# A change to a kernel

A Trainium2 kernel in Tile. Each change is traced through the code before it is run; then its result is given, and at the end why.

## The inputs

From the reference program:

~~~python
D_MODEL = 1024
BATCH = 1
SEQ = 512
DEPTH = 1
HEAD_DIM = 64
N_DIFF_HEADS = (D_MODEL // 2) // (2 * HEAD_DIM)
N_DIL_HEADS = (D_MODEL // 2) // HEAD_DIM
DIFF_WIDTH = N_DIFF_HEADS * 2 * HEAD_DIM
DIL_WIDTH = N_DIL_HEADS * HEAD_DIM
MIX_WIDTH = DIFF_WIDTH + DIL_WIDTH
D_FF = 256 * ((8 * D_MODEL // 3 + 255) // 256)
DILATED_CONFIGS = ((128, 1), (512, 4), (2048, 16))
NUM_BUCKETS = 32
MAX_DISTANCE = 2048
N_BIAS_COLS = 2 * N_DIFF_HEADS + N_DIL_HEADS
Q_BLOCK = 128
EPS = 1e-6
kernel_name = 'hybrid_diffattn_dilated_macaron'
_drawn_inputs = setup_inputs
def setup_inputs(seed: int = 0) -> dict:
    key = jax.random.key(seed)
    ks = jax.random.split(key, 20)
    f32 = jnp.float32
    nrm = lambda k, shape, scale: jax.random.normal(k, shape, f32) * scale
    gain = lambda k, shape: 1.0 + 0.05 * jax.random.normal(k, shape, f32)
    return {
        'x': jax.random.normal(ks[0], (BATCH, SEQ, D_MODEL), f32),
        'ffn1_norm': gain(ks[1], (DEPTH, D_MODEL)),
        'ffn1_w_gate': nrm(ks[2], (DEPTH, D_MODEL, D_FF), D_MODEL ** -0.5),
        'ffn1_w_up': nrm(ks[3], (DEPTH, D_MODEL, D_FF), D_MODEL ** -0.5),
        'ffn1_w_down': nrm(ks[4], (DEPTH, D_FF, D_MODEL), D_FF ** -0.5),
        'mix_norm': gain(ks[5], (DEPTH, D_MODEL)),
        'w_in': nrm(ks[6], (DEPTH, D_MODEL, 3 * MIX_WIDTH), D_MODEL ** -0.5),
        'lambda_q1': nrm(ks[7], (DEPTH, HEAD_DIM), 0.1),
        'lambda_k1': nrm(ks[8], (DEPTH, HEAD_DIM), 0.1),
        'lambda_q2': nrm(ks[9], (DEPTH, HEAD_DIM), 0.1),
        'lambda_k2': nrm(ks[10], (DEPTH, HEAD_DIM), 0.1),
        'subln_gain': gain(ks[11], (DEPTH, 2 * HEAD_DIM)),
        'w_out': nrm(ks[12], (DEPTH, MIX_WIDTH, D_MODEL), MIX_WIDTH ** -0.5),
        'ffn2_norm': gain(ks[13], (DEPTH, D_MODEL)),
        'ffn2_w_gate': nrm(ks[14], (DEPTH, D_MODEL, D_FF), D_MODEL ** -0.5),
        'ffn2_w_up': nrm(ks[15], (DEPTH, D_MODEL, D_FF), D_MODEL ** -0.5),
        'ffn2_w_down': nrm(ks[16], (DEPTH, D_FF, D_MODEL), D_FF ** -0.5),
        'rel_bias': nrm(ks[17], (NUM_BUCKETS, N_BIAS_COLS), 0.3),
        'final_norm': gain(ks[18], (D_MODEL,)),
    }
def setup_inputs(seed=0):
    import zlib
    import numpy as np
    out = dict(_drawn_inputs(seed))
    spreads = {}
    factors = {'lambda_k1': 25.056,
     'lambda_q2': 27.944,
     'lambda_k2': 42.028,
     'ffn2_norm': 3.125,
     'lambda_q1': 8.0,
     'mix_norm': 3.91}
    for name, (base, spread) in spreads.items():
        noise = np.random.default_rng([zlib.crc32(name.encode()), seed]).standard_normal(out[name].shape)
        drawn = base * np.exp(spread * noise) if base else spread * noise
        out[name] = __import__('jax').numpy.asarray(drawn.astype(out[name].dtype))
    for name, factor in factors.items():
        out[name] = (out[name] * factor).astype(out[name].dtype)
    return out
~~~

## The kernel

This version passes the check below. Parts that the changes do not touch are left out, as marked.

~~~python
import heapq
import math
from contextlib import ExitStack
import numpy as np
import concourse.bacc as _bacc
import concourse.bass as bass
import concourse.tile as _tile
from concourse import mybir
from concourse._compat import with_exitstack
from concourse.bass_utils import run_bass_kernel_spmd as _run
from concourse.masks import make_identity
F32 = mybir.dt.float32
F32R = mybir.dt.float32r
I32 = mybir.dt.int32
AF = mybir.ActivationFunctionType
ALU = mybir.AluOpType
AX = mybir.AxisListType
P = 128
S = 512
D = 1024
FF = 2816
KD = D // P
JF = FF // P
HD = 64
NQ = S // P
EPS = 1e-6
LAM0 = 0.8 - 0.6 * math.exp(-0.3 * 0)
NB = 32
MAXD = 2048
RL = 640
BIG = 1.0e30
LAM_MAX = 1.0e30
WARM = 7
DIRECT = (0, 7)
EARLY = (5, 3)
PAIRED = (6, 4)
# ... lines 37 to 47 stand in the diff
PSUM = bass.MemoryType.PSUM
DRAM = bass.MemoryType.DRAM
OFF = [0, 128, 384, 768]
@with_exitstack
def tile_macaron(ctx: ExitStack, tc, xs, xT, wf, wgu1, wst1, wd1, wdg1, wqk, wv, wo, wgu2, wst2, wd2,
                 wdg2, lams, relb, onehot, addc, out):
    nc = tc.nc
    V, A, G, T = nc.vector, nc.scalar, nc.gpsimd, nc.tensor
    ctx.enter_context(tc.manual_schedule(engines={mybir.EngineType.PE}))
    cp = ctx.enter_context(tc.tile_pool(name="cp", bufs=1))
    sl = ctx.enter_context(tc.tile_pool(name="sl", bufs=1))
    tp = ctx.enter_context(tc.tile_pool(name="tp", bufs=2))
    wp = ctx.enter_context(tc.tile_pool(name="wp", bufs=3))
    sp = ctx.enter_context(tc.tile_pool(name="sp", bufs=4))
    pp = ctx.enter_context(tc.tile_pool(name="pp", bufs=4, space=PSUM))
    dp = ctx.enter_context(tc.tile_pool(name="dp", bufs=1, space=DRAM))
    def slot(i, nm, dt=F32):
        return sl.tile([P, S], dt, tag=f"slot{i}", name=nm)
    def mm_bank(nm):
        return pp.tile([P, S], F32, tag="mm", name=nm, bufs=4)
    cp.tile([P, 96], F32, tag="pad", name="pad")
    xh = [cp.tile([P, S], F32R, tag=f"xh{k}", name=f"xh{k}") for k in range(KD)]
    xl = [cp.tile([P, S], F32R, tag=f"xl{k}", name=f"xl{k}") for k in range(KD)]
    sq = cp.tile([P, S], F32, tag="sq", name="sq")
    ones_m = cp.tile([P, P], F32, tag="ones", name="ones_m")
    ident = cp.tile([P, P], F32, tag="ident", name="ident")
    x = [None] + [cp.tile([P, S], F32, tag=f"x{k}", name=f"x{k}")[:] for k in range(1, KD)]
    x0 = sp.tile([P, S + 4 * KD + 1], F32, tag="x0", name="x0", bufs=1)
    sm = x0[:, S:]
    x[0] = x0[:, :S]
    w_all = wp.tile([P, 6 * 1024 + ODD], F32R, tag="w", name="w", bufs=1)
    w_used = [0]
    def w_place(shift=0):
        o = w_used[0] % 3 * 1024 + shift
        w_used[0] += 1
        return w_all[:, o:o + 1024], w_all[:, 3072 + o:4096 + o]
    def load_w(src, nm, n=1024, shift=0):
        raw = wp.tile([P, 1024], F32, tag="raw", name=f"raw_{nm}")
        nc.sync.dma_start(raw[:, :n], src)
        return (raw, *w_place(shift))
# ... lines 88 to 90 left out
    def get_w(src, nm, n=1024, shift=0):
        raw, h, l = load_w(src, nm, n, shift)
        split_w(raw, h, l, 0, n)
        return h, l
    def mm3(po, wh, wl, mh, ml, first, last, on=False):
        T.matmul(po, wh, mh, start=first, stop=False, skip_group_check=on)
        T.matmul(po, wh, ml, start=False, stop=False, skip_group_check=on)
        T.matmul(po, wl, mh, start=False, stop=last, skip_group_check=on)
    def gain(norm, k):
        return sm[:, norm * KD + k:norm * KD + k + 1]
# ... lines 101 to 108 left out
    def early_x(nm):
        return ([slot(28 + k, f"eh{nm}{k}", F32R) for k in range(KD)],
                [slot(36 + k, f"el{nm}{k}", F32R) for k in range(KD)])
    def square_x(k):
        if k == 0:
            A.activation(sq[:], x[k], AF.Square)
        else:
            t = tp.tile([P, S], F32, tag="ob", name=f"sqt{k}")
            A.activation(t[:], x[k], AF.Square)
            G.tensor_tensor(sq[:], sq[:], t[:], op=ALU.add)
    def rsqrt_steps(v, n, nm):
# ... lines 120 to 122 left out
        def guess():
            V.tensor_single_scalar(yi[:], v.bitcast(I32), 1, op=ALU.logical_shift_right)
            V.tensor_scalar(yi[:], yi[:], -1.0, float(0x5F3759DF), op0=ALU.mult, op1=ALU.add)
        def newton():
            V.scalar_tensor_tensor(t[:], y, -0.5, y, op0=ALU.mult, op1=ALU.mult)
            V.tensor_tensor(t[:], t[:], v, op=ALU.mult)
            V.scalar_tensor_tensor(y, t[:], 1.5, y, op0=ALU.add, op1=ALU.mult)
# ... lines 130 to 135 left out
    def rstd(nm, res):
        def means():
            ps = pp.tile([P, S], F32, tag="s", name=f"st_{nm}", bufs=2)
            for i in range(NQ):
                T.matmul(ps[:, i:i + 1], sq[:, i * P:(i + 1) * P], ones_d[:, 0:1],
                         start=True, stop=True)
            v = sp.tile([P, NQ], F32, tag="nv", name=f"nv_{nm}")
            V.tensor_scalar_add(v[:], ps[:, :NQ], EPS)
            y = rsqrt_small(v[:], NQ, nm)
            col = res["col"] = sp.tile([P, NQ], F32, tag="rcol", name=f"rcol_{nm}")
            V.tensor_copy(col[:], y)
            dg = res["dg"] = tp.tile([P, S], F32, tag="ptb", name=f"dg_{nm}")
            for i in range(NQ):
                V.tensor_scalar_mul(dg[:, i * P:(i + 1) * P], ident[:], col[:, i:i + 1])
        def spread():
            pb = pp.tile([P, S], F32, tag="s", name=f"bc_{nm}", bufs=2)
            T.matmul(pb[:], ones_m[:], res["dg"][:], start=True, stop=True)
# ... lines 153 to 155 left out
    def ffn(wgu, wst, wd, wdg, n0, n1, norm, early, res, nm, hooks, ended, first=None,
            bias=None, last=None):
        eh, el = early
        ah, al, due = [None] * JF, [None] * JF, []
        nx, th, tl = [], [], []
        def activated(j, t):
            h = ah[j] = slot(j, f"ah{nm}{j}", F32R)
            l = al[j] = slot(JF + j, f"al{nm}{j}", F32R)
# ... lines 164 to 178 left out
        def normed_x(p):
            for k in (2 * p, 2 * p + 1):
                n = slot(8 + k, f"nx{nm}{k}")
# ... lines 182 to 186 left out
        def t_places():
            rows = [tp.tile([P, 5 * HS], F32R, tag=f"pr{p % 2}", name=f"tt{nm}{p}")
                    for p in range(4)]
            more = tp.tile([P, 12 * HS], F32R, tag="tx", name=f"tx{nm}", bufs=1)
            tl.extend(t[:, :4 * HS] for t in rows)
            th.extend(more[:, 4 * p * HS:4 * (p + 1) * HS] for p in range(3))
            th.append([t[:, 4 * HS:] for t in rows])
        def normed_t(p):
# ... lines 195 to 197 left out
            u0, u1 = slice(0, HS), slice(HS, S)
            V.tensor_tensor(t0[:, u0], t0[:, u0], t0[:, u1], op=ALU.subtract)
            V.tensor_tensor(t0[:, u1], t1[:, u1], t0[:, u1], op=ALU.subtract)
            V.scalar_tensor_tensor(t1[:, u1], t1[:, u1], -1.0, t0[:, u0],
                                   op0=ALU.mult, op1=ALU.subtract)
            V.scalar_tensor_tensor(t1[:, u0], t1[:, u1], -1.0, t1[:, u0],
                                   op0=ALU.mult, op1=ALU.subtract)
            for i, t in enumerate((t0, t1)):
                c = slice(i * S, (i + 1) * S)
                if p < 3:
                    A.copy(th[p][:, c], t[:])
                    V.tensor_tensor(tl[p][:, c], t[:], th[p][:, c].bitcast(F32), op=ALU.subtract)
                else:
                    for q, u in enumerate((u0, u1)):
                        h = th[p][2 * i + q]
                        A.copy(h, t[:, u])
                        V.tensor_tensor(tl[p][:, i * S + q * HS:i * S + (q + 1) * HS], t[:, u],
                                        h.bitcast(F32), op=ALU.subtract)
        def up(j):
            wh, wl = up_w[j]
            pu = ups[j] = pp.tile([P, S], F32, tag="t", name=f"pu{nm}{j}", bufs=2)
            for k in range(KD):
                o = k // 2 * P + k % 2 * 4 * P
                o = slice(o, o + P)
                mm3(pu[:], wh[:, o], wl[:, o], xh[k][:], xl[k][:], k == 0, k == KD - 1)
                yield k
        def up_weights(j):
            up_w[j] = get_w(wst[j - n1][1], f"su{nm}{j}")
        ups, up_w = {}, {}
        left, right = slice(0, HS), slice(HS, S)
# ... lines 228 to 245 stand in the diff
                return wdg[u[1], u[2]], wdg[u[1], u[2] + 1]
            return [wst[u[1] + i - n1][int(u[0] == "u")] for i in range(2)]
        def sum_slots(u):
            if u[0] == "d":
                return GROUP_SUMS[u[1]][u[2] // 2]
            if u == units[0]:
                return PAIR_SLOTS[0][:2]
            if u[1] == PLAIN + 8:
                return GROUP_SUMS[0][u[0] == "u"]
            o = 2 if u[0] == "g" else 4
            return PAIR_SLOTS[(u[1] - PLAIN) // 2 % 4][o:o + 2]
        sums, raws, second, made, half, g, hs = {}, {}, {}, {}, [], {}, {}
        def weight_sums(u):
            r0, r1 = rows(u)
            a11, a21, a22 = r0[:, :512], r1[:, :512], r1[:, 512:]
            sums[u] = []
            for i, (a, b) in enumerate(((a21, a22), (a11, a21))):
                t = slot(sum_slots(u)[i], f"s{2 * i + 1}{nm}{'_'.join(map(str, u))}")
                nc.sync.dma_start(t[:], a)
                nc.gpsimd.dma_start(t[:], b, accum_op=ALU.add)
# ... lines 266 to 272 stand in the diff
                raws[u].append(t)
# ... lines 274 to 280 stand in the diff
                    "s4": second.get(u)}[o[0]]
        def total(t):
            u, o = ops[t]
            r0 = raws[u][0]
            if o[0] == "s2":
                s2 = second[u] = tp.tile([P, S], F32, tag="ob", name=f"s2{nm}{t}")[:]
                V.tensor_tensor(s2, sums[u][0][:], r0[:, :512], op=ALU.add)
            else:
# ... lines 289 to 297 stand in the diff
                    h, l = w_place(ODD)
                    half.extend([(h[:, :512], l[:, :512]), (h[:, 512:], l[:, 512:])])
                    if t and ops[t - 1][1][0] == "p":
                        half.pop(0)
                made[t] = half.pop(0)
            A.copy(made[t][0], source(t))
        def low(t):
            h, l = made[t]
            V.tensor_tensor(l, source(t), h.bitcast(F32), op=ALU.subtract)
        def moving(u, block):
            if u[0] == "d":
                return [hs[PLAIN + 8 * u[1] + 2 * p][block] for p in range(4)]
            if block[0] == "b":
                k, c = int(block[1]) - 1, (left, right)[int(block[2]) - 1]
                return [(xh[2 * p + k][:, c], xl[2 * p + k][:, c]) for p in range(4)]
            i = ("t1", "t3", "t4", "t2").index(block)
            c = slice(i * HS, (i + 1) * HS)
            return [(th[p][i] if p == 3 else th[p][:, c], tl[p][:, c]) for p in range(4)]
        events, count = [], [0]
        def at(time, rank, f, *a):
            count[0] += 1
            heapq.heappush(events, (time, rank, count[0], f, a))
        def put(time, f, *a):
            at(time, 0, f, *a)
        def run(until):
            while events and events[0][0] <= until:
                _, _, _, f, a = heapq.heappop(events)
                f(*a)
        def add(o, a, b):
            V.tensor_tensor(o, a, b, op=ALU.add)
        def mul(o, a, b):
            V.tensor_tensor(o, a, b, op=ALU.mult)
        def less(o, a, b):
            V.tensor_tensor(o, a, b, op=ALU.subtract)
        def stt(o, a, f, b, op1):
# ... lines 333 to 338 stand in the diff
                po = mm_bank(f"pd{nm}{m}")
                for k in range(PLAIN):
                    c = slice(k * P, (k + 1) * P)
                    mm3(po[:], h[:, c], l[:, c], ah[k][:], al[k][:], k == 0, k == PLAIN - 1)
                put(starts[t + 1], stt, x[m], po[:], 0.5, x[m], ALU.add)
                return
            if t == begin[u]:
                made[u] = {}
                for b, tag in zip("wxyz", bank_tags(u)):
                    made[u][b] = pp.tile([P, S], F32, tag=tag, name=f"p{b}{u[0]}{nm}{t}",
                                         bufs=4 if tag == "mm" else 2)[:, :HS]
            banks = made[u]
            seeded = o[0] not in ("a11", "s3")
            for p, mv in enumerate(moving(u, o[2])):
                c = slice(p * P, (p + 1) * P)
                mm3(banks[o[1]], h[:, c], l[:, c], *mv, not seeded and p == 0, p == 3, seeded)
            if o[0] == "a11":
                put(starts[t + 1], A.copy, banks["x"], banks["w"])
            elif o[0] == "s2":
                put(starts[t + 1], A.copy, banks["y"], banks["x"])
            elif u[0] == "d":
# ... lines 360 to 367 stand in the diff
            j = u[1]
            pw, px, py, pz = (banks[b] for b in "wxyz")
            p7 = (sq if u[0] == "u" else res["bc"])[:, left]
            def silu(r, c, p, scale=1.0):
                if r not in g.setdefault(j, {}):
                    g[j][r] = tp.tile([P, S], F32, tag="ptb", name=f"g{r}{nm}{j}")
                A.activation(g[j][r][:, c], p, AF.Silu, scale=scale)
            def times_up(r, c):
                mul(g[j][r][:, c], ups[j + r][:, c], g[j][r][:, c])
            if o == "s3":
                put(t, A.copy, p7, pz)
            elif u[0] == "g":
                if o == "a12":
                    if j == n1:
                        put(t, silu, 0, left, pw)
                        put(t + STEP, times_up, 0, left)
                    else:
                        at(t + STEP, 2, silu, 0, left, pw)
                elif o == "s1":
                    put(t, add, res["bc"][:, right], py, p7)
                elif o == "a22":
                    put(t, add, p7, px, p7)
                    put(t + STEP * (j > n1), silu, 1, slice(0, S), res["bc"][:], -1.0)
                elif o == "s4":
                    put(t, silu, 0, right, py)
                    if j == n1:
                        put(t, times_up, 1, slice(0, S))
                        put(t + STEP, times_up, 0, right)
                        kept(j, t, t - 2 * STEP, t + STEP)
            else:
                g0, g1 = g[j][0], g[j][1]
                if o == "a12":
                    put(t, mul, g0[:, left], pw, g0[:, left])
                elif o == "s1":
                    put(t, add, sq[:, right], py, p7)
                elif o == "a22":
                    put(t, add, sq[:, left], px, p7)
                    put(t, stt, g1[:], sq[:], -1.0, g1[:], ALU.mult)
                elif o == "s4":
                    put(t, mul, g0[:, right], py, g0[:, right])
                    kept(j, t - STEP, t - 3 * STEP, t)
        def kept(j, t1, t0, t2):
# ... lines 410 to 414 left out
            def parts(t, h, l, a):
                put(t, cast, h, a)
                put(t + STEP, rest, l, a, h)
            if j < PLAIN:
                for r, t in ((1, t1), (0, t2)):
                    h = ah[j + r] = slot(j + r, f"ah{nm}{j + r}", F32R)
                    l = al[j + r] = slot(JF + j + r, f"al{nm}{j + r}", F32R)
                    parts(t + STEP, h[:], l[:], g[j][r][:])
                return
            places = [lambda n=n, i=i: slot(i, f"h{n}{nm}{j}", F32R)
                      for n, i in enumerate(PAIR_SLOTS[(j - PLAIN) // 2 % 4])]
            t = {}
            def b11():
                t["b"] = places[0]()
                A.copy(t["b"][:, left], g0[:, left])
# ... lines 430 to 444 left out
            def t1_rest():
                t["l1"] = places[6]()
                rest(t["l1"][:], g1[:], t["h1"][:])
                b = hs[j] = {"b11": (t["b"][:, left], t["b"][:, right])}
                for n, i, c in (("b21", 2, left), ("b22", 2, right), ("t1", 0, left),
                                ("t3", 0, right), ("t4", 1, left), ("t2", 1, right)):
                    b[n] = t[f"h{i}"][:, c], t[f"l{i}"][:, c]
            put(t0 + STEP, b11)
            put(t0 + 2 * STEP, lambda: rest(t["b"][:, right], g0[:, left], t["b"][:, left]))
            put(t1 + STEP, b2)
            n = max(t1, t2)
            put(n, less, g0[:, left], g0[:, left], g0[:, right])
            put(n + STEP, b2_rest)
            put(n + STEP, less, g0[:, right], g1[:, right], g0[:, right])
            put(n + 2 * STEP, t0_parts)
            put(n + 2 * STEP, stt, g1[:, right], g1[:, right], -1.0, g0[:, left], ALU.subtract)
            put(n + 2 * STEP, stt, g1[:, left], g1[:, right], -1.0, g1[:, left], ALU.subtract)
            at(n + 3 * STEP, 5, t1_parts)
            late = 2 * STEP * (j > n1)
            at(n + 3 * STEP + late, 1, t0_rest)
            at(n + 4 * STEP + late, 1, t1_rest)
        def down_step(t, u, o, banks):
            _, group, m = u
            pw, px, py, pz = (banks[b] for b in "wxyz")
            p7 = res["bc"][:, left]
            x0_, x1_ = x[m], x[m + 1]
            if o == "s3":
                put(t, A.copy, p7, pz)
                for c in (left, right):
                    put(t + STEP, stt, x1_[:, c], p7, -0.5, x1_[:, c], ALU.add)
            elif o == "a12":
                put(t, stt, x0_[:, left], pw, 0.5, x0_[:, left], ALU.add)
            elif o == "s1":
                put(t, stt, x1_[:, right], py, -0.5, x1_[:, right], ALU.add)
            elif o == "a22":
# ... lines 480 to 497 stand in the diff
                            if s0 in seen:
                                time = max(time, starts[begin[seen[s0]] + 2])
                            seen[s0] = u
                            if u == ("g", PLAIN + 10):
                                time += STEP
                            at(time, 1, weight_sums, u)
                        at(starts[t] - 7 * STEP, 1.5, load, u)
                    if o[0] in ("s2", "s4"):
                        at(starts[t] - 5 * STEP, 2, total, t)
                    at(starts[t] - 4 * STEP, 3, high, t)
# ... lines 508 to 514 stand in the diff
                for k in up(n1 + i):
                    prepared(n1 + i, k)
                    run((8 * i + k - 15) * 680)
            run(1 << 40)
        j0 = 0
        if first is not None:
            j0 = 2
            due += first
        prepare = {(n0 - 2 + p // 2, 1 + p % 2 * 4): (normed_x, p) for p in range(4)}
        prepare.update({(n0, 3): (normed_t, 0), (n0, 7): (normed_t, 1),
                        (n0 + 1, 3): (normed_t, 2), (n0 + 2, 0): (normed_t, 3)})
        def prepared(j, k):
            if (j, k) in prepare:
                f, p = prepare[j, k]
                f(p)
        order = ExitStack()
        for j in range(j0, n1):
            if j == n0:
                order.enter_context(tc.manual_schedule(engines={mybir.EngineType.SP,
                                                                mybir.EngineType.Pool}))
            mv = (eh, el) if j < n0 else (xh, xl)
            if j == 2 and first is not None:
                pg, pu = [pp.tile([P, S], F32, tag="t", name=f"p{c}{nm}2", bufs=2) for c in "gu"]
            else:
                pg = mm_bank(f"pg{nm}{j}")
                pu = mm_bank(f"pu{nm}{j}")
            for hf in range(2):
                wh, wl = get_w(wgu[j, hf], f"gu{nm}{j}_{hf}")
                for kk in range(4):
                    k = hf * 4 + kk
                    for c, pt in ((0, pg), (1, pu)):
                        o = kk * 256 + c * P
                        mm3(pt[:], wh[:, o:o + P], wl[:, o:o + P], mv[0][k][:], mv[1][k][:],
                            k == 0, k == KD - 1)
# ... lines 549 to 555 left out
                    if (j, k) == (n0, 0):
                        weight_sums(units[0])
# ... lines 558 to 563 left out
    ones_d = sp.tile([P, 1], F32, tag="onesd", name="ones_d", bufs=1)
    G.memset(ones_d[:], 1.0 / D)
    one = sp.tile([P, 1], F32, tag="one", name="one", bufs=1)
    A.copy(one[:], ones_d[:])
    warm = pp.tile([P, S], F32, tag="s", name="warm", bufs=2)
    for i in range(WARM):
        T.matmul(warm[:, :P], ones_m[:], ones_m[:], start=True, stop=True)
    heads = [[mm_bank(f"p{c}a{j}") for c in "gu"] for j in range(2)]
    sqts = {}
    early = early_x("a")
    def add_square(k):
        V.tensor_tensor(sq[:], sq[:], sqts[k][:], op=ALU.add)
    with tc.manual_schedule(engines={mybir.EngineType.DVE, mybir.EngineType.Activation}):
        for t in range(4):
            raw = wp.tile([P, 1024], F32, tag="raw", name=f"raw_f{t}")
            h, l = w_place()
            for kk in range(2):
# ... lines 581 to 593 left out
                else:
                    sqts[k] = slot(4 + k, f"sqt{k}")
                    A.activation(sqts[k][:], x[k], AF.Square)
                if k > 1:
                    add_square(k - 1)
                for j in range(2):
                    for c in range(2):
                        o = kk * 512 + (2 * j + c) * P
                        mm3(heads[j][c][:], h[:, o:o + P], l[:, o:o + P],
                            early[0][k][:], early[1][k][:], k == 0, k == KD - 1)
        add_square(KD - 1)
# ... lines 605 to 616 left out
    def bias_rows():
        oh, rb, ac = bias_in
        bv = tp.tile([P, 1280], F32, tag="pr0", name="bv")[:16, :RL]
        for c0 in (0, 320):
            pb = pp.tile([P, S], F32, tag="s", name=f"pbias{c0}", bufs=2)
            T.matmul(pb[:16, :320], rb[:], oh[:, c0:c0 + 320], start=True, stop=True)
# ... lines 623 to 625 left out
    def strip(h, i):
        b = slot(8 + i, f"strip{h}")
# ... lines 628 to 634 left out
    def squared(m, t, put):
        if m == 1:
            put(t + STEP, A.activation, sq[:], x[m], AF.Square)
            return
        sqt = {}
        def square():
            sqt[0] = tp.tile([P, S], F32, tag="ptb", name=f"sqd{m}")
            A.activation(sqt[0][:], x[m], AF.Square)
        put(t + STEP, square)
        put(t + 2 * STEP, lambda: V.tensor_tensor(sq[:], sq[:], sqt[0][:], op=ALU.add))
    def to_mixer(m, t, put):
        g = gain(1, m)
        put(t + STEP, lambda: A.activation(xh[m][:], x[m], AF.Copy, scale=g))
        squared(m, t, put)
        put(t + 2 * STEP, lambda: V.scalar_tensor_tensor(xl[m][:], x[m], g, xh[m][:].bitcast(F32),
# ... lines 650 to 665 left out
    V.tensor_tensor(nlam[:], nlam[:], keep[:], op=ALU.add)
# ... lines 667 to 676 left out
    V.tensor_scalar_mul(sub8[:], sm[:, 4 * KD:4 * KD + 1], 1.0 - LAM0)
    plan = ["q0", "v0", "q1", "v1", "q2", "q3", "q4", "v2", "q5", "q6", "v3", "q7"]
    v_end = [8 * plan.index(f"v{u // 2}") + 8 for u in range(8)]
    at = {}
    def put(t, rank, f, *a):
        at.setdefault(t, []).append((rank, f, a))
    units, chunks = [], []
    held = {}
    def unit(src, nm):
        units.append((src, nm))
        return len(units) - 1
    loaded, ready, later = {}, {}, []
    def load(n):
        if n < len(units) and n not in loaded:
            loaded[n] = load_w(*units[n])
# ... lines 692 to 699 left out
    def prep(n, now=False):
        if n >= len(units):
            return
        load(n)
        for c in (0, 512):
            if now:
# ... lines 706 to 713 left out
    def v_chunks(qr):
# ... lines 715 to 717 left out
        def chunk(c):
# ... lines 719 to 721 left out
            if kh == 0:
                st["ps"] = mm_bank(f"pv{qr}{i}")
            po = st["ps"][:, :256]
            wh, wl = ready[us[kh]]
            xs = slice(i * P, (i + 1) * P)
            for k in range(4 * kh, 4 * kh + 4):
                o = (k % 4) * 256
                T.matmul(po, xh[k][:, xs], wh[:, o:o + 256], start=k == 0, stop=False)
                T.matmul(po, xl[k][:, xs], wh[:, o:o + 256], start=False, stop=False)
                T.matmul(po, xh[k][:, xs], wl[:, o:o + 256], start=False, stop=k == KD - 1)
            if kh == 1:
                if hf == 0:
                    vt[vi, i] = slot(vi * 4 + i, f"v{vi}{i}")
                A.activation(vt[vi, i][:, hf * 256:hf * 256 + 256], po, AF.Copy,
# ... lines 736 to 738 left out
        return [lambda c=c: chunk(c) for c in range(2 * NQ)]
    qk = {}
    lo, hi = slice(0, 64), slice(64, 128)
    def qk_chunks(u):
        us = [unit(wqk[u, hf], f"qk{u}{hf}") for hf in range(2)]
        st = {}
        def chunk(k):
            if k == 0:
                st["pq"] = mm_bank(f"pq{u}")
                st["pk"] = mm_bank(f"pk{u}")
            wh, wl = ahead(us[k // 4]) if k % 4 == 0 else ready[us[k // 4]]
            for c, pt in ((0, st["pq"]), (1, st["pk"])):
                o = (k % 4) * 256 + c * P
                mm3(pt[:], wh[:, o:o + P], wl[:, o:o + P], xh[k][:], xl[k][:],
                    k == 0, k == KD - 1)
        def tiles():
            b0 = 31 + (u % 2) * 6
            qk[u] = [slot(b0 + i, f"{n}{u}", F32R)
                     for i, n in enumerate(("q0", "q1", "k0", "k1", "l0", "l1"))]
            return qk[u]
        def scaled():
            tq = st["tq"] = slot(28, f"tq{u}")
            tk = st["tk"] = slot(30, f"tk{u}")
# ... lines 762 to 800 left out
        return [lambda k=k: chunk(k) for k in range(KD)]
    mh, ml = [None] * KD, [None] * KD
    def attention(u, s):
        diff = u < 4
        st = {}
        def begin():
            st["b"] = [strip(2 * u + m, (u % 2) * 2 + m) for m in range(2)]
            st["pr"] = [tp.tile([P, 1280], F32, tag=f"pr{m}", name=f"pr{u}{m}") for m in range(2)]
            for n in ("mx", "ls", "rl"):
                st[n] = sp.tile([P, 2, NQ], F32, tag=n, name=f"{n}{u}")
            for n in ("cc", "cs", "ss"):
                st[n] = sp.tile([P, NQ], F32, tag=n, name=f"{n}{u}")
        def score(m, i):
# ... lines 814 to 817 left out
            ps = pp.tile([P, S], F32, tag="s", name=f"sc{u}{m}{i}", bufs=2)
            qi = slice(i * P, (i + 1) * P)
            T.matmul(ps[:, :n], qs[:, qi], ks[:, :n], start=True, stop=False)
            T.matmul(ps[:, :n], qs[:, qi], ls[:, :n], start=False, stop=True)
            pi = st["pr"][m][:, OFF[i]:OFF[i] + w]
            V.tensor_tensor_reduce(out=pi, in0=ps[:, :w], in1=st["b"][m][:, w - 1::-1],
                                   op0=ALU.add, op1=ALU.min, scale=1.0, scalar=3.0e38,
                                   accum_out=st["mx"][:, m, i:i + 1])
            A.activation(pi, pi, AF.Exp, scale=-1.0, bias=st["mx"][:, m, i:i + 1],
                         accum_out=st["ls"][:, m, i:i + 1])
        def combine(i):
            V.reciprocal(st["rl"][:, :, i:i + 1], st["ls"][:, :, i:i + 1])
            if diff:
# ... lines 831 to 833 left out
                ri = slice(OFF[i], OFF[i] + (i + 1) * P)
                p0, p1 = st["pr"]
                V.scalar_tensor_tensor(p0[:, ri], p1[:, ri], c, p0[:, ri],
                                       op0=ALU.mult, op1=ALU.add)
        def turn(m, i):
            w = (i + 1) * P
            pt = pp.tile([P, S], F32, tag="t", name=f"pt{u}{m}{i}", bufs=2)
            for k in range(i + 1):
                T.transpose(pt[:, k * P:(k + 1) * P],
# ... lines 843 to 846 left out
        def values(m, i):
            if "po" not in st:
                st["po"] = mm_bank(f"po{u}")
                st["po3"] = st["po"][:].rearrange("p (i d) -> p i d", i=NQ)
            d0, dn = (0, P) if diff else (m * HD, HD)
            fo = (u % 4) * P
            for k in range(i + 1):
                T.matmul(st["po3"][:, i, d0:d0 + dn], st["ptb", m, i][:, k * P:(k + 1) * P],
                         vt[u // 4, k][:, fo + d0:fo + d0 + dn], start=k == 0, stop=k == i)
        def squares():
            ob_ = tp.tile([P, S], F32, tag="ob", name=f"ob{u}")
            ob = st["ob"] = ob_[:].rearrange("p (i d) -> p i d", i=NQ)
            if diff:
                V.tensor_scalar_mul(st["cs"][:], st["rl"][:, 0, :], kap[:])
                for i in range(NQ):
                    A.activation(ob[:, i, :], st["po3"][:, i, :], AF.Square,
                                 scale=st["cs"][:, i:i + 1], accum_out=st["ss"][:, i:i + 1])
        def mean():
            f = st["f"] = sp.tile([P, NQ, 1], F32, tag="f", name=f"f{u}")
# ... lines 866 to 868 left out
            V.tensor_scalar(ss[:], ss[:], 1.0 / P, kap_eps[:], op0=ALU.mult, op1=ALU.add)
            st["y"], st["rs"] = rsqrt_steps(ss[:], NQ, f"a{u}")
        def scale(a=0, b=NQ):
# ... lines 872 to 881 left out
        def finish():
            ot = pp.tile([P, S], F32, tag="t", name=f"ot{u}", bufs=2)
            for i in range(NQ):
                T.transpose(ot[:, i * P:(i + 1) * P], st["ob"][:, i, :], ident[:])
            h = mh[u] = slot(12 + 2 * u, f"mh{u}", F32R)
            l = ml[u] = slot(13 + 2 * u, f"ml{u}", F32R)
# ... lines 888 to 899 left out
        put(s - 3, 0, begin)
# ... lines 901 to 903 left out
        for i in range(NQ):
# ... lines 905 to 921 left out
        if quick:
            put(e - 1, 13, scale, 0, NQ - 1)
            put(e, 9, scale, NQ - 1, NQ)
# ... lines 925 to 933 left out
    wo_units = [unit(wo[m], f"wo{m}") for m in range(KD)]
    wo_ps = {}
    def wo_mm(m, ks):
        wh, wl = ready[wo_units[m]]
        for k in ks:
            o = k * P
            mm3(wo_ps[m][:], wh[:, o:o + P], wl[:, o:o + P], mh[k][:], ml[k][:],
                k == 0, k == KD - 1)
    def wo_chunk(m, c):
        if c == 0:
            if m + 2 < WO:
                prep(wo_units[m] + 2)
            wo_ps[m] = mm_bank(f"pwo{m}")
# ... lines 947 to 949 left out
    chunks += [lambda m=m: wo_mm(m, [KD - 2]) for m in range(WO)]
# ... lines 951 to 958 left out
    with tc.manual_schedule(engines={mybir.EngineType.PE, mybir.EngineType.DVE,
                                     mybir.EngineType.Activation}):
        lows = []
        for t in range(max(len(chunks), max(at) + 1)):
            evs = sorted(at.get(t, []), key=lambda e: e[0])
# ... lines 964 to 969 left out
                if r >= 10:
                    f(*a)
            if lows:
                lows.pop(0)()
            if later:
                hi_, lo_ = later.pop(0)
                hi_()
                lows.append(lo_)
        assert not later
        for f in lows:
            f()
    def wo_end(m):
        V.tensor_tensor(x[m], wo_ps[m][:], x[m], op=ALU.add)
        split_x(m, 2, early[0][m], early[1][m])
        square_x(m)
    early = early_x("b")
    for m in range(WO):
        wo_mm(m, [KD - 1])
    prep(wo_units[WO], True)
    for m in range(WO):
        wo_end(m)
    for m in range(WO, KD):
        if m > WO:
            prep(wo_units[m], True)
        wo_ps[m] = mm_bank(f"pwo{m}")
        wo_mm(m, range(KD))
        wo_end(m)
    eps = sp.tile([P, 1], F32, tag="eps", name="eps", bufs=1)
# ... lines 998 to 1025 stand in the diff
        V.reciprocal(y[:], y[:])
        V.scalar_tensor_tensor(t[:], y[:], -0.5, y[:], op0=ALU.mult, op1=ALU.mult)
        V.scalar_tensor_tensor(t[:], ps[:, :n], EPS, t[:], op0=ALU.add, op1=ALU.mult)
        V.scalar_tensor_tensor(y[:], t[:], 1.5, y[:], op0=ALU.add, op1=ALU.mult)
        dg = fin["dg", hh] = tp.tile([P, S], F32, tag="ptb", name=f"dgl{hh}")
        for i in range(n):
            V.tensor_scalar_mul(dg[:, i * P:(i + 1) * P], ident[:], y[:, i:i + 1])
    def final_spread(hh):
        pb = fin["pb", hh] = pp.tile([P, S], F32, tag="mm", name=f"bcl{hh}", bufs=4)
        T.matmul(pb[:, :HS], ones_m[:], fin["dg", hh][:, :HS], start=True, stop=True)
    def final_out(hh, pairs):
        c = slice(hh * HS, (hh + 1) * HS)
        pb = fin["pb", hh]
        for g2 in pairs:
            y = cp.tile([P, S], F32, tag=f"xh{hh * 4 + g2}", name=f"y{hh}{g2}")
            y2 = y[:].rearrange("p (m q) -> p m q", m=2)
            for j in range(2):
                m = 2 * g2 + j
                V.scalar_tensor_tensor(y2[:, j, :], x[m][:, c], sm[:, 3 * KD + m:3 * KD + m + 1],
                                       pb[:, :HS], op0=ALU.mult, op1=ALU.mult)
                if hh == 1 and g2 == KD // 2 - 1:
                    nc.sync.dma_start(out[m * P:(m + 1) * P, c], y2[:, j, :])
            if hh == 0 or g2 < KD // 2 - 1:
# ... lines 1049 to 1059 stand in the diff
    ffn(wgu2, wst2, wd2, wdg2, EARLY[1], PAIRED[1], 2, early, n3, "b",
        {(0, 4): means, (0, 7): spread}, squared, last=last)
_INS = ["xs", "xT", "wf", "wgu1", "wst1", "wd1", "wdg1", "wqk", "wv", "wo", "wgu2", "wst2", "wd2", "wdg2",
        "lams", "relb", "onehot", "addc"]
_OUT_SHAPE = [D, S]
def _bucket(n):
    n = np.maximum(n, 0)
    ex = NB // 2
    nf = np.maximum(n, 1).astype(np.float32)
    large = ex + (np.log(nf / np.float32(ex)) / np.float32(math.log(MAXD / ex))
                  * np.float32(NB - ex)).astype(np.int32)
    large = np.minimum(large, NB - 1)
    return np.where(n < ex, n, large)
def _shape_constants():
    d = np.arange(RL) - (P - 1)
    b = _bucket(d)
    ok = (d >= 0) & (d < S)
    onehot = ((np.arange(NB)[:, None] == b[None, :]) & ok[None, :]).astype(np.float32)
    mult = ((d <= 128) * 1 + (d % 4 == 0) * 1 + (d % 16 == 0) * 1) * ok
    addc = np.zeros((16, RL), np.float32)
    addc[:8] = np.where(ok, 0.0, BIG)
    addc[8:] = np.where(mult > 0, -np.log(np.maximum(mult, 1)), BIG)
    return onehot, addc
def kernel(x, ffn1_norm, ffn1_w_gate, ffn1_w_up, ffn1_w_down, mix_norm, w_in,
           lambda_q1, lambda_k1, lambda_q2, lambda_k2, subln_gain, w_out,
           ffn2_norm, ffn2_w_gate, ffn2_w_up, ffn2_w_down, rel_bias, final_norm):
    a = np.asarray
    def pair_tiles(l, r):
        n = l.shape[1] // P
# ... lines 1089 to 1094 left out
    def block_tiles(g, u, n):
        t = np.stack([col_tiles(w)[n:].reshape(JF - n, P, KD, P) for w in (g, u)], axis=1)
        t = np.concatenate([t[:, :, :, 0::2], t[:, :, :, 1::2]], axis=3)
        return np.ascontiguousarray(t).reshape(JF - n, 2, P, KD * P)
    def group_tiles(w):
        t = w[:, :, PLAIN * P:].reshape(KD, P, 2, 4, 2, P)
        return np.ascontiguousarray(t.transpose(2, 0, 1, 4, 3, 5)).reshape(2, KD, P, 8 * P)
# ... lines 1102 to 1107 left out
    gcol = lambda g: a(g).reshape(KD, P).T
# ... lines 1109 to 1111 left out
    xT = a(x[0]).T
# ... lines 1113 to 1115 left out
    arrays = {
# ... lines 1117 to 1121 left out
        "wd1": np.ascontiguousarray(wd1[:, :, :PLAIN * P]),
# ... lines 1123 to 1128 left out
        "wd2": np.ascontiguousarray(wd2[:, :, :PLAIN * P]),
# ... lines 1130 to 1143 left out
    return np.ascontiguousarray(r.results[0]["out_0_dram"].T).reshape(1, S, D)
~~~

## The check

Each version is built for the chip and then run in the instruction-level simulator with its race detector on. The run must end, and the outputs must be finite and agree with the reference within bounds. A version can fail by a data race, a semaphore race, a deadlock, NaN or inf, wrong values, a read of memory that it has not written, or a refusal by the build. The simulator fills memory that was never written with NaN and refuses most reads of bytes that still belong to an earlier tile. Tile gives a tile its slot at its first write; tiles of one tag take their slots in the order in which the code first writes them, while other ready work may be reordered; a deadlock over slots is found when the kernel is built.

## Change 1, to the kernel above

~~~diff
--- before.py
+++ after.py
@@ -37,11 +37,10 @@
 PLAIN = 6
 SEVEN = (("a11", "w", "b11"), ("s3", "z", "t3"), ("s2", "x", "t2"), ("a12", "w", "b21"),
          ("s1", "y", "t1"), ("a22", "x", "t4"), ("s4", "y", "b22"))
-LAST_SEVEN = SEVEN[:4] + (SEVEN[5], SEVEN[4], SEVEN[6])
 PAIR_SLOTS = ((6, 7, 16, 17, 18, 19, 20), (28, 29, 30, 31, 32, 33, 21),
               (34, 35, 36, 37, 38, 39, 40), (41, 42, 12, 13, 43, 14, 15))
 GROUP_SUMS = (((8, 9), (10, 11), (8, 9), (10, 11)), ((8, 9), (10, 11), (0, 1), (2, 3)))
-STEP, PLAIN_STEP = 1410, 4080
+STEP, PLAIN_STEP, HALF_STEP = 1410, 4080, 2130
 HS = S // 2
 ODD = 8
 F32_MAX = 3.4028234e38
@@ -228,18 +227,21 @@
         units = [("g", n1)]
         for j in range(n1 + 2, PLAIN + 8, 2):
             units += [("g", j), ("u", j)]
-        units += [("p", m) for m in range(5)] + [("d", 0, m) for m in range(0, KD, 2)]
+        plain = 5 if last is None else 3
+        units += [("p", m) for m in range(plain)] + [("d", 0, m) for m in range(0, KD, 2)]
         for j in range(PLAIN + 8, JF, 2):
             units += [("g", j), ("u", j)]
-        units += [("p", m) for m in range(5, KD)] + [("d", 1, m) for m in range(0, KD, 2)]
+        units += [("p", m) for m in range(plain, KD if last is None else KD - 2)]
+        units += [("d", 1, m) for m in range(0, KD, 2)]
+        if last is not None:
+            units += [(h, m) for h in "lr" for m in (KD - 2, KD - 1)]
         ops, begin, starts, now = [], {}, [], 0
         for u in units:
             begin[u] = len(ops)
-            seven = LAST_SEVEN if last is not None and u == units[-1] else SEVEN
-            for o in (("p",),) if u[0] == "p" else seven:
+            for o in ((u[0],),) if u[0] in "plr" else SEVEN:
                 ops.append((u, o))
                 starts.append(now)
-                now += PLAIN_STEP if u[0] == "p" else STEP
+                now += {"p": PLAIN_STEP, "l": HALF_STEP, "r": HALF_STEP}.get(u[0], STEP)
         starts.append(now)
         def rows(u):
             if u[0] == "d":
@@ -266,7 +268,7 @@
                 sums[u].append(t)
         def load(u):
             raws[u] = []
-            whole = [wd[u[1]]] if u[0] == "p" else [rows(u)[0], rows(u)[1][:, 512:]]
+            whole = [wd[u[1]]] if u[0] in "pl" else [rows(u)[0], rows(u)[1][:, 512:]]
             for a in whole:
                 t = wp.tile([P, 1024], F32, tag="raw", name=f"raw{len(raws[u])}{nm}{u[0]}")
                 nc.sync.dma_start(t[:, :a.shape[-1]], a)
@@ -274,7 +276,7 @@
         def source(t):
             u, o = ops[t]
             r0 = raws[u][0]
-            if o[0] == "p":
+            if o[0] in ("p", "l"):
                 return r0[:, :PLAIN * P]
             return {"a11": r0[:, :512], "a12": r0[:, 512:], "a22": raws[u][-1][:, :512],
                     "s1": sums[u][0][:], "s3": sums[u][1][:], "s2": second.get(u),
@@ -289,9 +291,9 @@
                 V.tensor_tensor(second[u], r0[:, 512:], second[u], op=ALU.add)
         def high(t):
             u, o = ops[t]
-            if o[0] == "p":
+            if o[0] in ("p", "l"):
                 half.clear()
-                h, l = w_place()
+                h, l = w_place(ODD * (o[0] == "l"))
                 made[t] = h[:, :PLAIN * P], l[:, :PLAIN * P]
             else:
                 if not half:
@@ -333,6 +335,9 @@
             V.scalar_tensor_tensor(o, a, f, b, op0=ALU.mult, op1=op1)
         def product(t):
             u, o = ops[t]
+            if o[0] in ("l", "r"):
+                half_product(t, u[1], o[0])
+                return
             h, l = made.pop(t)
             if o[0] == "p":
                 m = u[1]
@@ -360,8 +365,19 @@
                 down_step(starts[t + 1], u, o[0], banks)
             else:
                 pair_step(starts[t + 1], u, o[0], banks)
+        def half_product(t, m, o):
+            c = left if o == "l" else right
+            h, l = made[t] if o == "l" else made[t - 2]
+            po = mm_bank(f"p{o}{nm}{m}")
+            for k in range(PLAIN):
+                w = slice(k * P, (k + 1) * P)
+                mm3(po[:, :HS], h[:, w], l[:, w], ah[k][:, c], al[k][:, c],
+                    k == 0, k == PLAIN - 1)
+                last(starts[t], m, o, k, put)
+            put(starts[t + 1], stt, x[m][:, c], po[:, :HS], 0.5, x[m][:, c], ALU.add)
+            last(starts[t + 1], m, o, PLAIN, put)
         def bank_tags(u):
-            seq = [v for v in units if v[0] != "p"]
+            seq = [v for v in units if v[0] not in "plr"]
             n = seq.index(u)
             return ("mm",) * 4 if n == 0 or n % 2 else ("s", "t", "t", "s")
         def pair_step(t, u, o, banks):
@@ -480,18 +496,16 @@
                 put(t, stt, x1_[:, left], px, -0.5, x1_[:, left], ALU.add)
             else:
                 put(t, stt, x0_[:, right], py, 0.5, x0_[:, right], ALU.add)
-            if last is not None and u == units[-1]:
-                last(t, o, put)
-            elif group == 1 and o in ("a22", "s4"):
+            if group == 1 and o in ("a22", "s4") and (last is None or m < KD - 2):
                 ended(m + (o == "a22"), t, put)
         def pipeline():
             seen = {}
             for t, (u, o) in enumerate(ops):
-                if o[0] == "p":
+                if o[0] in ("p", "l"):
                     at(starts[t] - 2 * PLAIN_STEP, 1, load, u)
                     at(starts[t] - 3 * STEP, 3, high, t)
                     at(starts[t] - 2 * STEP, 2.5, low, t)
-                else:
+                elif o[0] != "r":
                     if t == begin[u]:
                         if u != units[0]:
                             time, s0 = starts[t] - 14 * STEP, sum_slots(u)
@@ -508,7 +522,7 @@
                     at(starts[t] - 3 * STEP, 2.5, low, t)
                 at(starts[t], 4, product, t)
             if bias is not None:
-                at(starts[begin["p", 5]], 5, bias[0])
+                at(starts[begin["p", plain]], 5, bias[0])
                 at(starts[begin["d", 1, 0] + 2], 5, bias[1])
             up_weights(n1 + 1)
             for i in range(2):
@@ -998,28 +1012,36 @@
     G.memset(eps[:], EPS)
     root = sp.tile([P, 1], F32, tag="root", name="root", bufs=1)
     fin = {}
-    def last(t, o, put):
-        left, right = slice(0, HS), slice(HS, S)
-        if o == "s3":
-            fin["sq"] = [slot(4 + i, f"sql{i}") for i in range(2)]
-        q6, q7 = fin["sq"]
-        for name, n, q, c in (("a12", KD - 2, q6, left), ("a22", KD - 1, q7, left),
-                              ("s1", KD - 1, q7, right), ("s4", KD - 2, q6, right)):
-            if o == name:
-                put(t, A.activation, q[:, c], x[n][:, c], AF.Square)
-        if o == "s3":
-            put(t, A.activation, root[:], eps[:], AF.Sqrt)
-        elif o == "s1":
-            put(t, final_means, 0)
-        elif o == "s4":
-            put(t, final_end)
+    def last(t, m, o, k, put):
+        hh = int(o == "r")
+        c = slice(hh * HS, (hh + 1) * HS)
+        if k == PLAIN:
+            q = fin.setdefault("sq", {})
+            if m not in q:
+                q[m] = slot(4 + m - (KD - 2), f"sql{m}")
+            put(t, A.activation, q[m][:, c], x[m][:, c], AF.Square)
+            if m == KD - 2:
+                put(t, lambda: V.tensor_tensor(sq[:, c], sq[:, c], q[m][:, c], op=ALU.add))
+            if (o, m) == ("r", KD - 1):
+                put(t, final_end)
+        elif (o, m, k) == ("l", KD - 2, 0):
+            A.activation(root[:], eps[:], AF.Sqrt)
+        elif (o, m, k) == ("r", KD - 2, PLAIN - 2):
+            final_means(0)
+            final_rstd(0)
+        elif (o, m, k) == ("r", KD - 1, PLAIN - 3):
+            final_spread(0)
+            final_out(0, range(1))
     def final_means(hh):
         ps = pp.tile([P, S], F32, tag="mm", name=f"st_n4{hh}", bufs=4)
         n = NQ // 2
         for i in range(n):
             c = slice((hh * n + i) * P, (hh * n + i + 1) * P)
-            for q, src in enumerate((sq, *fin["sq"])):
-                T.matmul(ps[:, i:i + 1], src[:, c], ones_d[:, 0:1], start=q == 0, stop=q == 2)
+            for q, src in enumerate((sq, fin["sq"][KD - 1])):
+                T.matmul(ps[:, i:i + 1], src[:, c], ones_d[:, 0:1], start=q == 0, stop=q == 1)
+        fin["ps", hh] = ps
+    def final_rstd(hh):
+        ps, n = fin["ps", hh], NQ // 2
         y = sp.tile([P, n], F32, tag="ly", name=f"ly{hh}")
         t = sp.tile([P, n], F32, tag="lt", name=f"lt{hh}")
         A.activation(y[:], ps[:, :n], AF.Sqrt, bias=eps[:])
@@ -1049,11 +1071,11 @@
                 nc.sync.dma_start(
                     out[2 * g2 * P:(2 * g2 + 2) * P, c].rearrange("(m p) q -> p m q", p=P), y2)
     def final_end():
-        final_spread(0)
-        final_out(0, range(1))
         final_means(1)
-        final_out(0, range(1, 4))
+        final_out(0, range(1, 2))
+        final_rstd(1)
         final_spread(1)
+        final_out(0, range(2, 4))
         final_out(1, range(4))
     n3 = {}
     means, spread = rstd("n3", n3)
~~~

### Trace

**Step 1. The diff in order.**
- Constants: `LAST_SEVEN` goes and `HALF_STEP` 2130 arrives. `GROUP_SUMS` and `PAIR_SLOTS` are context, unaltered.
- Units: with `last` set, `plain` is 3. The p units are m = 0..2, then 3..5 before group 1. Four units `("l",6) ("l",7) ("r",6) ("r",7)` follow the last `("d",1,6)`.
- `load`, `source`, `high`: l behaves as p, with `w_place(ODD)` in `w_all` and tag `raw`.
- `product` / `half_product`: PSUM tag `mm`; reads `made[t]` or `made[t - 2]`, and `ah[k]`, `al[k]` by half columns.
- `bank_tags`, `down_step`: l and r are skipped; with `last` set, `ended` is not called for m 6 and 7.
- `pipeline`: l is prepared like p, r only gets `product`; the bias key becomes `plain`.
- `last`: new signature; tags `slot4`, `slot5` for `sql6`, `sql7`; adds into `sq`.
- `final_means` splits off `final_rstd`; two sources instead of three.
- `final_end`: reordered.

**Step 2. Indices of the four new units.** With op numbers n..n+3 for l6, l7, r6, r7, r6 reads `made[n]` and r7 reads `made[n+1]`. `half_product` never pops `made`, so both entries exist. r needs no `raws` entry because `elif o[0] != "r"` skips the preparation. `"plr"` contains neither d, g nor u. Names and shapes agree: `wd[u[1]]` is 768 columns, and `source` takes `r0[:, :PLAIN * P]`.

**Step 3. Can l weights overwrite a half still waiting in `w_all`?** In the second FFN n1 is 4. Group 1 has 28 d ops. The first follows a p, so it takes only a second half; 27 remain, making 13 full places and one first half for the last `s4`. Going back, the places hold (s4), (s1, a22), (s2, a12). l6 takes the place of (s2, a12) at `starts[t] - 3 * STEP`, which is the start time of s1; rank 3 only comes before that s1 product, and a12's product came one STEP earlier. l7 takes (s1, a22)'s place 2100 before l6, while a22's product is at 2820 before. The shift ODD matches the d places, so the 8 edge columns do not collide. The largest end is 4096 + 2048 + 8 = 6152, the width of `w_all`. These places hold up.

**Step 4. `raw`, three buffers.** d6 loads two tiles at 14 STEP = 19740 before l6, l6 loads at 8160 before, l7 at 6030 before. l7 reuses d6's `r0`; its last read is the s4 `total` at 6 STEP = 8460 before l6. That precedes 6030, so the reader is already in program order.

**Step 5. Who else holds the memory of `ah` when l and r read it?** `activated` and `kept` give `ah[j] = slot(j, ...)` and `al[j] = slot(JF + j, ...)` for j below 6. So `ah[0..5]` are tags `slot0`..`slot5` and `al` are `slot22`..`slot27`. `slot` is `sl.tile(..., tag=f"slot{i}")` in pool `sl` with `bufs=1`: one buffer per tag.

`sum_slots` for a d unit returns `GROUP_SUMS[u[1]][u[2] // 2]`. For group 1:
- m = 0: (8, 9)
- m = 2: (10, 11)
- m = 4: (0, 1)
- m = 6: (2, 3)

`weight_sums(("d",1,4))` therefore makes a new tile of tag `slot0` and one of `slot1`, and fills them by `nc.sync.dma_start(t[:], a)` and an accumulating Pool DMA. Before the change all p units came before `("d",1,0)`, so the last reader of `ah[0]` was p7, earlier in program order, and the sums could take the buffers. Now the last readers of `ah[0..3]` are l6, l7, r6 and r7, all after the whole of group 1.

**Step 6. Does any line move those sums or copy `ah`?** No hunk changes `GROUP_SUMS` or `sum_slots`. `half_product` reads `ah[k][:, c]` directly. The time rule with `seen` only follows earlier users of the same sum slots, not `ah`. The sums for m = 4 are requested 14 STEP before `("d",1,4)` begins, long before l6.

**Step 7. What this means for execution.** The tile in `slot0` called `ah{nm}0` is released only after all of its accessors, which now include the r7 matmul. The new tile gets the buffer at its first write, the sync DMA of the sums. That DMA must wait for r7's matmul on `ah[0]`. The d(1,4) ops `s3` and `s1` have `sums[u][1]` and `sums[u][0]` as weights: `high` copies them through `A.copy(made[t][0], source(t))`, and the PE product reads that copy. PE is under `tc.manual_schedule`, so its instructions keep code order, and d(1,4) stands ahead of l6..r7. The circle is:
- DMA into `slot0` waits for r7 on PE;
- r7 stands behind d(1,4) `s1` on PE;
- `s1` waits for its weights, which wait for that DMA.

The same circle exists for `slot1`, and for `slot2`, `slot3` through d(1,6). Nothing timing-dependent can open it.

**Step 8. The square tiles, independently.** `last(starts[t + 1], 6, "l", 6, put)` calls `slot(4, "sql6")`, and l7 calls `slot(5, "sql7")`; their first write is the Square. `slot4` and `slot5` are `ah[4]` and `ah[5]`, which r6 and r7 still read for k = 4, 5. Then at `("r", KD - 2, PLAIN - 2)`, that is k = 4 of r6, `final_means(0)` puts on PE a matmul reading `fin["sq"][KD - 1][:, c]` (`slot5`). It needs the ACT Square, which needs `ah[5]` released, which needs r6 k = 5 and r7, behind it on PE. This is a second cycle.

**Step 9. Remaining places.** In `final_means`, q7 left is squared after l7, and q6 is folded into `sq` by the DVE add, so two sources suffice. For m < 6, `ended` still adds the squares. `final_rstd(1)` and `final_spread(1)` follow `final_means(1)`; `fin["ps", hh]` is set before it is read. The `mm` tag gains at most a bank per half product plus the mean and broadcast tiles, of four buffers; order in the code follows PE order. The p count of 3 moves d(0,·) sums earlier, into slots 8 to 11, where only the long-finished normalised x stood. The bias key `("p", plain)` is ("p", 5) in the first FFN, as before. Legality: the new DVE and ACT operands are on SBUF or PSUM.

**Step 10. Weighing.** The code keeps `ah[0..5]` alive past the place where `slot0`..`slot3` are given to weight sums, and past the first write of `sql6` and `sql7`. Both are circular waits on every schedule, since PE order is fixed and each tag has one buffer. Wrong values or a stale read would need the buffer to be handed over early, which the release rule prevents. The expected failure is a slot deadlock found at the build.

Verdict before the run: it deadlocks (chance of passing: 3 in 100).

### Result

The version deadlocked.

~~~text
DeadlockException: Deadlock detected!
Tile s1bd_1_4_9972 (needed by I-9973, InstDMACopy from kernel.py::266) is waiting for a slot of tag 'slot0' of pool 'sl' (bufs=1); all of that tag's slots are held by ahb0_6695.
If the tiles on a line above must be live at the same time, raise bufs= for their tag or give some of them another tag.
  line 1163, in kernel: with _tile.TileContext(nc) as tc:
~~~

## Trying a fix

Step 7 found it: `s1bd_1_4` is the `slot0` sum that I-9973 fills, and `ahb0` holds the only buffer until r7. The repair must give group 1 sums slots without `ah`, and `sql6` and `sql7` likewise, by step 8. Tags 8 to 11 carry only sums by then.

~~~diff
--- before.py
+++ after.py
@@ -250,5 +250,5 @@
         def sum_slots(u):
             if u[0] == "d":
-                return GROUP_SUMS[u[1]][u[2] // 2]
+                return GROUP_SUMS[u[1] if last is None else 0][u[2] // 2]
             if u == units[0]:
                 return PAIR_SLOTS[0][:2]
@@ -1019,5 +1019,5 @@
             q = fin.setdefault("sq", {})
             if m not in q:
-                q[m] = slot(4 + m - (KD - 2), f"sql{m}")
+                q[m] = slot(8 + m - (KD - 2), f"sql{m}")
             put(t, A.activation, q[m][:, c], x[m][:, c], AF.Square)
             if m == KD - 2:
~~~

Both circles lose their `ah` edge. The `seen` rule delays the sums of d(1,4) and d(1,6) until two ops into d(1,0) and d(1,2), after the `s1` low part last read the old sums, as group 0 already does. The squares follow the sums of d(1,4) in `slot8` and `slot9`. No space is added and the first FFN keeps its slots. The main risk is a further fault in the new tail, in `mm` banks or left-out lines. Chance of passing: 85 in 100.

The patched version passed the check.

The pass shows that no circular wait on `ah` is left: in the second FFN group 1's sums take tags 8 to 11, and the two squares follow in 8 and 9. In the first FFN the sums of d(1,4) and d(1,6) still take the tags of `ah`, whose readers there all stand ahead of group 1. This cures the fault for the check, though neither hunk was tested alone and the patched version was not run on a chip. In the second FFN the sums of d(1,4) and d(1,6) are requested two ops later than in change 1. The half products stay, and the first FFN keeps its slots.

## Why change 1 failed

A tag with `bufs=1` passes to its next tile only after the last reader of the present one, and an in-order engine cannot reach a reader that stands behind work needing the next tile. The first half is Tile's slot rule, the second the PE order under `manual_schedule`. Before the change every `p` product stood ahead of `("d",1,0)`, so no read of `ah` was left when group 1 took over its tags.

On a chip. The build stops while the instructions are being ordered, so no program exists and nothing reaches a chip.

The trace in hindsight. Steps 5 to 7 decided it, by following each tag from `ah` to the group 1 sums and on to r7.

Step 8's second cycle was not run by itself, since the build stopped at the first. The patched version moves those tiles to `slot8` and `slot9`, so the pass does not show whether the cycle alone would have stopped the build.

Step 9's word that the normalised x in slots 8 to 11 was long finished rests partly on left-out lines of `normed_t`. The patched version passed with sums placed there.

To carry over. When a reordering moves the last reader of a tile later, list every tile that shares its tag. Where that reader still holds the buffer that a later tile needs, check that the later tile is not needed by work that the reader must wait for, such as work ahead of it on an in-order engine.
